# A change to a kernel

A Trainium2 kernel in Tile for eight cores. Each change is traced through the code before it is run; then its result is given, and at the end why.

## The inputs

From the reference program:

~~~python
D_MODEL = 1024
BATCH = 1
SEQ = 256
DEPTH = 2
CHUNK = 64
N_A_LAYERS = max(1, DEPTH // 2)
N_B_LAYERS = DEPTH - N_A_LAYERS
GLA_HEADS = 4
GLA_DK = D_MODEL // 2 // GLA_HEADS
GLA_DV = D_MODEL // GLA_HEADS
GLA_GATE_RANK = 16
GLA_GATE_TAU = 16.0
GLA_HK = GLA_HEADS * GLA_DK
GLA_HV = GLA_HEADS * GLA_DV
GLA_IN = 2 * GLA_HK + 2 * GLA_HV + GLA_GATE_RANK
DIFF_HEADS = 8
DIFF_DH = D_MODEL // (2 * DIFF_HEADS)
DIFF_DV = 2 * DIFF_DH
DIFF_QK = DIFF_HEADS * DIFF_DH
Q_BLOCK = 128
REL_BUCKETS = 32
REL_MAX_DIST = 128
MOE_GROUPS = 4
MOE_EXPERTS_PER_GROUP = 4
MOE_EXPERTS = MOE_GROUPS * MOE_EXPERTS_PER_GROUP
MOE_TOPK = 2
MOE_FF = D_MODEL // 2
DEEPNORM_ALPHA = (2.0 * DEPTH) ** 0.25
DEEPNORM_BETA = (8.0 * DEPTH) ** -0.25
LN_EPS = 1e-5
NEG_INF = -1e30
kernel_name = 'hybrid_gla_diffattn_hmoe_yoco'
_drawn_inputs = setup_float32
def setup_float32(seed: int = 0) -> dict:
    key = jax.random.key(0)
    ks = jax.random.split(key, 24)
    def nrm(k, shape, scale):
        return jax.random.normal(k, shape, jnp.float32) * scale
    D = D_MODEL
    return {
        'x': nrm(ks[0], (BATCH, SEQ, D), 1.0),
        'a_w_in': nrm(ks[1], (N_A_LAYERS, D, GLA_IN), D ** -0.5),
        'a_w_gate2': nrm(ks[2], (N_A_LAYERS, GLA_GATE_RANK, GLA_HK), GLA_GATE_RANK ** -0.5),
        'a_b_gate': nrm(ks[3], (N_A_LAYERS, GLA_HK), 0.1),
        'a_g_norm': 1.0 + nrm(ks[4], (N_A_LAYERS, GLA_HV), 0.02),
        'a_w_out': nrm(ks[5], (N_A_LAYERS, GLA_HV, D), GLA_HV ** -0.5 * DEEPNORM_BETA),
        'kv_w': nrm(ks[6], (D, 2 * DIFF_QK + DIFF_HEADS * DIFF_DV), D ** -0.5),
        'b_w_q': nrm(ks[7], (N_B_LAYERS, D, 2 * DIFF_QK), D ** -0.5),
        'b_lam_q1': nrm(ks[8], (N_B_LAYERS, DIFF_DH), 0.1),
        'b_lam_k1': nrm(ks[9], (N_B_LAYERS, DIFF_DH), 0.1),
        'b_lam_q2': nrm(ks[10], (N_B_LAYERS, DIFF_DH), 0.1),
        'b_lam_k2': nrm(ks[11], (N_B_LAYERS, DIFF_DH), 0.1),
        'b_g_sub': 1.0 + nrm(ks[12], (N_B_LAYERS, DIFF_DV), 0.02),
        'b_w_out': nrm(ks[13], (N_B_LAYERS, DIFF_HEADS * DIFF_DV, D), (DIFF_HEADS * DIFF_DV) ** -0.5 * DEEPNORM_BETA),
        'rel_table': nrm(ks[14], (REL_BUCKETS, DIFF_HEADS), 0.2),
        'moe_w_group': nrm(ks[15], (DEPTH, D, MOE_GROUPS), D ** -0.5),
        'moe_b_group': nrm(ks[16], (DEPTH, MOE_GROUPS), 0.01),
        'moe_w_router': nrm(ks[17], (DEPTH, D, MOE_EXPERTS), D ** -0.5),
        'moe_b_router': nrm(ks[18], (DEPTH, MOE_GROUPS, MOE_EXPERTS_PER_GROUP), 0.01),
        'moe_w_gate': nrm(ks[19], (DEPTH, MOE_EXPERTS, D, MOE_FF), D ** -0.5),
        'moe_w_up': nrm(ks[20], (DEPTH, MOE_EXPERTS, D, MOE_FF), D ** -0.5),
        'moe_w_down': nrm(ks[21], (DEPTH, MOE_EXPERTS, MOE_FF, D), MOE_FF ** -0.5 * DEEPNORM_BETA),
        'ln_g': 1.0 + nrm(ks[22], (DEPTH, 2, D), 0.02),
        'ln_b': nrm(ks[23], (DEPTH, 2, D), 0.02),
    }
def setup_float32(seed=0):
    import zlib
    import numpy as np
    out = dict(_drawn_inputs(seed))
    spreads = {}
    factors = {'a_b_gate': 4.601,
     'a_g_norm': 7.799,
     'b_lam_k1': 8.0,
     'b_lam_q2': 8.0,
     'b_g_sub': 8.0,
     'moe_b_group': 7.457,
     'moe_b_router': 7.872}
    for name, (base, spread) in spreads.items():
        noise = np.random.default_rng([zlib.crc32(name.encode()), seed]).standard_normal(out[name].shape)
        drawn = base * np.exp(spread * noise) if base else spread * noise
        out[name] = jnp.asarray(drawn.astype(out[name].dtype))
    for name, factor in factors.items():
        out[name] = (out[name] * factor).astype(out[name].dtype)
    return out
def setup_inputs():
    return {k: jnp.asarray(v).astype(jnp.bfloat16) for k, v in setup_float32(0).items()}
~~~

## The kernel

This version passes the check below. Parts that the changes do not touch are left out, as marked.

~~~python
import math
import numpy as np
import concourse.bass as bass
from concourse import mybir
BF = mybir.dt.bfloat16
F32 = mybir.dt.float32
I32 = mybir.dt.int32
ALU = mybir.AluOpType
ACT = mybir.ActivationFunctionType
AX = mybir.AxisListType
G = [list(range(8))]
R8 = ("core_a", "core_b", "hbm")
R4 = ("core_a", "core_b")
ALPHA = 4.0 ** 0.25
EPS = 1e-5
LAMBDA_INIT = 0.8 - 0.6 * math.exp(-0.3)
CAPS = (64, 96)
def input_shard_spec():
    return {
        "a_w_gate2": (None, None, R4),
        "a_b_gate": (None, R4),
        "a_g_norm": (None, R8),
        "a_w_out": (None, R8, None),
        "b_w_out": (None, R8, None),
        "rel_table": (None, R8),
        "moe_w_gate": (None, R8, None, None),
        "moe_w_up": (None, R8, None, None),
        "moe_w_down": (None, R8, None, None),
    }
def rel_bucket_of(rel):
    n = abs(rel)
    base = 16 if rel > 0 else 0
    if n < 8:
        return base + n
    large = 8
    for i, edge in enumerate(BUCKET_EDGES):
        if n >= edge:
            large = 9 + i
    return base + min(large, 15)
BUCKET_EDGES = (12, 16, 23, 32, 46, 64, 91)
C_ID, C_TRI, C_PRE, C_PM, C_U, C_CH, C_END = 0, 128, 256, 384, 512, 576, 578
B_E, B_SJ, B_END = 0, 384, 512
def token_key(p):
    return (p // 64) * 16 + p % 16
def pair_key(p):
    return (p // 32) * 16 + p % 16
def row_block():
    p = np.arange(128)
    rows = np.tile(np.concatenate([p, token_key(p), pair_key(p)])[None, :], (128, 1))
    cols = np.stack([p, p // 64 * 64, ((p // 16) % 4) * 32 + token_key(p), p % 16, p % 16 + 16, p // 64, token_key(p), pair_key(p)], 1)
    return np.concatenate([rows, cols], 1).astype(np.float32)
def short_block():
    c = np.zeros((32, B_END), np.float32)
    for idx in range(383):
        c[rel_bucket_of(idx - 255), B_E + idx] = 1.0
    p = np.arange(128)
    c[(p // 16) % 4, B_SJ + p] = 1.0
    return c
def kernel(tc, ins, outs):
# ... lines 60 to 69 left out
    with ExitStack() as es:
# ... lines 71 to 74 left out
        dr = es.enter_context(tc.tile_pool(name="dr", bufs=1, space=bass.MemoryType.DRAM))
        def bank(dt=F32, cols=512):
            return ps.tile([128, cols], dt, name="bank", tag="bank")
        def T(name, shape, dt=BF):
            return sb.tile(shape, dt, name=name)
        def dma(after=None, **kw):
            d = tc.keep_in_program_order(nc.sync.dma_start(**kw))
            for g in after or ():
                tc.add_manual_dep(d.ins, g.ins.name, sync_dep)
            return d
# ... lines 85 to 92 left out
        def load_rw(l, put):
            for part, n in enumerate(("moe_w_group", "moe_w_router")):
                put(out=rwp[part][:, l], in_=ins[n][l].rearrange("(j c h) e -> c j (h e)", j=4, h=2))
# ... lines 96 to 98 left out
        def cmp(dst, src, k, op, mul=None):
            nc.vector.tensor_scalar(dst, src, sca[:, k:k + 1], mul, op0=op, **({} if mul is None else dict(op1=ALU.mult)))
# ... lines 101 to 111 left out
        ident = cst[:, C_ID:C_ID + 128]
# ... lines 113 to 146 left out
        ewd = [[T(f"ewd{l}{e}", [128, 4, 1024]) for e in range(2)] for l in range(2)]
        def moe_pieces(l):
            out_ = []
            for e in range(2):
                for dst, n in ((ewg[l][e], "moe_w_gate"), (ewu[l][e], "moe_w_up")):
                    src = ins[n][l, e].rearrange("(k p) f -> p k f", p=128)
                    for h in range(2):
                        out_.append((dst[:, h * 4:(h + 1) * 4, :], src[:, h * 4:(h + 1) * 4, :]))
            for h in range(2):
                for e in range(2):
                    src = ins["moe_w_down"][l, e].rearrange("(k p) f -> p k f", p=128)
                    out_.append((ewd[l][e][:, :, h * 512:(h + 1) * 512], src[:, :, h * 512:(h + 1) * 512]))
            return out_
        pieces = [moe_pieces(l) for l in range(2)]
        def split(l, at, k):
            dst, src = pieces[l][at]
            pieces[l][at:at + 1] = [(dst[:, :k], src[:, :k]), (dst[:, k:], src[:, k:])]
        split(0, 6, 1)
        split(0, 3, 1)
        def load_pieces(l, n, after=None):
            for _ in range(n):
                dst, src = pieces[l].pop(0)
                dma(after, out=dst, in_=src)
# ... lines 170 to 173 left out
        def load_attn_qk(after=None):
            for i, (src, base) in enumerate(((qw, 0), (qw, 512), (kvw, 0), (kvw, 512))):
                dma(after, out=wqk[:, :, i, :], in_=src[:, :, bass.ds(pid_s * 64 + base, 64)])
        def load_attn_v(after=None):
            dma(after, out=wo[1][:], in_=ins["b_w_out"][0])
            dma(after, out=wav[:], in_=kvw[:, :, bass.ds(pid_s * 128 + 1024, 128)])
# ... lines 180 to 188 left out
        copy_rr = [0]
        def evac(dst, src):
            copy_rr[0] ^= 1
            if copy_rr[0]:
                return nc.vector.tensor_copy(dst, src)
            return nc.scalar.copy(dst, src)
        mm = nc.tensor.matmul
# ... lines 196 to 198 left out
        pinned = tc.keep_in_program_order
        order_dep = mybir.DependencyInfo(mybir.DependencyClass.NoSync, mybir.DependencyReason.DATA)
        def table(f, behind=None):
            a = nc.scalar.activation(scr[:], eps_t[:], f)
            gates["table"] = a
            if behind is None:
                pinned(a)
            else:
                tc.add_manual_dep(a.ins, behind.ins.name, order_dep)
        gates = {}
        def warm(n, after=None):
            b = bank()
            for i in range(n):
                m = pinned(mm(b[:], lhsT=ones_bf[:, 0:128], rhs=ones_bf[:], start=True, stop=True))
                if after is not None and i == 0:
                    tc.add_manual_dep(m.ins, after.ins.name, sync_dep)
# ... lines 215 to 262 left out
        td = dr.tile([128 * 384], BF, name="td")
        skew = td[127:127 + 128 * 383].rearrange("(p f) -> p f", p=128)
        nc.vector.tensor_tensor(kd[:], kp[:, 0:256], ek[:, 0:256], op=ALU.mult)
        S = T("S", [128, 3, 128], F32)
        Sb = T("Sb", [128, 4, 128])
        for c in range(4):
# ... lines 269 to 273 left out
            else:
                nc.vector.scalar_tensor_tensor((S if c < 3 else Sb)[:, c, :], S[:, c - 1, :], dec[:, c:c + 1], sp[:, 0:128],
                                               op0=ALU.mult, op1=ALU.add)
            if c < 3:
                nc.scalar.copy(Sb[:, c, :], S[:, c, :])
        rp = bank()
        for k in range(8):
# ... lines 281 to 283 left out
        sr = T("sr", [128, 256], F32)
        nc.vector.scalar_tensor_tensor(sr[:], rt[:], 1.0, rp[:, 0:256], op0=ALU.add, op1=ALU.mult)
        qT = T("qT", [128, 256])
        qp = bank()
# ... lines 288 to 290 left out
        gnh = T("gnh", [128, 1], F32)
        nc.gpsimd.tensor_scalar(gnh[:], gn[:], 0.5, None, op0=ALU.mult)
        lng = T("lng", [128, 4, 256])
        lnb = T("lnb", [128, 4, 256])
        def ln_params(hf, put):
            for i, dst in enumerate((lng, lnb)):
                b = bank()
                pinned(mm(b[:], lhsT=sht[0:4, B_SJ:B_SJ + 128], rhs=lnp[:, i, hf * 2:hf * 2 + 2, :], start=True, stop=True))
                pinned(put(dst[:, hf * 2:hf * 2 + 2, :].rearrange("p a f -> p (a f)"), b[:]))
# ... lines 300 to 313 left out
        def outproj0():
            b = bank()
            for tt in range(2):
                pinned(mm(b[:, tt:tt + 1], lhsT=osq[:, tt * 128:(tt + 1) * 128], rhs=onesq[:, 0:1], start=True, stop=True))
            pinned(nc.scalar.copy(ssq[:], b[:, 0:2]))
            for t in range(2):
                for hf in range(2):
# ... lines 321 to 323 left out
                    if hf == 0:
                        v_ = pinned(nc.vector.tensor_copy(dst, b[:]))
                    else:
                        a_ = pinned(nc.scalar.copy(dst, b[:]))
            return v_, a_
        ssq = T("ssq", [128, 2], F32)
        ssr = T("ssr", [128, 2], F32)
        cu0 = T("cu0", [128, 2, 64])
        alphaI = T("alphaI", [128, 128], F32)
        nc.vector.tensor_scalar(alphaI[:], ident, ALPHA, None, op0=ALU.mult)
        gbT = T("gbT", [128, 2, 2, 2, 4])
        gbE = T("gbE", [128, 2, 2, 2, 4], F32)
        rwg = T("rwg", [128, 2, 8, 20])
        rc = T("rc", [128, 2, 2, 20], F32)
        nones = T("nones", [128, 128])
        nc.gpsimd.memset(nones[:], -1.0)
        def ln_columns():
            b = bank(BF, 1024)
            for l in range(2):
                for i in range(2):
                    for hf in range(2):
                        c = ((l * 2 + i) * 2 + hf) * 4
                        pinned(nc.tensor.transpose(b[:, c:c + 4], lnp[:, i, 2 * l, hf:256:2], ident[0:4, 0:4]))
                        half = slice(hf * 128, (hf + 1) * 128)
                        pinned(nc.tensor.transpose(b[:, 32 + c:36 + c], lnp[:, i, 2 * l, half], ident[0:4, 0:4]))
            pinned(nc.vector.tensor_copy(gbT[:].rearrange("p l i h j -> p (l i h j)"), b[:, 0:32]))
            pinned(nc.vector.tensor_copy(gbE[:].rearrange("p l i h j -> p (l i h j)"), b[:, 32:64]))
        def norm_evac(l, k, dst, src, on_vector):
            g, b = (gbE[:, l, i, k % 2, k // 2:k // 2 + 1] for i in range(2))
            if on_vector:
                nc.vector.tensor_scalar(dst, src, g, b, op0=ALU.mult, op1=ALU.add)
            else:
                nc.scalar.activation(dst, src, ACT.Identity, scale=g, bias=b)
        def router_prep(l):
            for part, c0, w in ((0, 0, 4), (1, 4, 16)):
                pinned(nc.scalar.copy(rw[:, l, :, c0:c0 + w], rwp[part][:, l].rearrange("c j (h e) -> c (j h) e", h=2)))
            for hf in range(2):
                pinned(nc.vector.tensor_tensor(
                    rwg[:, l].rearrange("p (j h) e -> p h j e", h=2)[:, hf], rw[:, l].rearrange("p (j h) e -> p h j e", h=2)[:, hf],
                    gbT[:, l, 0, hf].unsqueeze(2).to_broadcast([128, 4, 20]), op=ALU.mult))
        def router_consts(l, b):
            pinned(mm(b[:, 20:40], lhsT=ones_bf[0:1, 0:128], rhs=rb[:, l, :], start=True, stop=False))
            for k in range(8):
                pinned(mm(b[:, 20:40], lhsT=gbT[:, l, 1, k % 2, k // 2:k // 2 + 1].to_broadcast([128, 128]), rhs=rw[:, l, k, :],
                          start=False, stop=(k == 7)))
            for k in range(8):
                pinned(mm(b[:, 0:20], lhsT=nones[:], rhs=rwg[:, l, k, :], start=(k == 0), stop=(k == 7)))
        def router_keep(l, b):
            pinned(nc.vector.tensor_copy(rc[:, l].rearrange("p a e -> p (a e)"), b[:, 0:40]))
        own = T("own", [128, 2, 64])
        nc.gpsimd.memset(own[:], 0.0)
        zero = T("zero", [128, 128])
        nc.gpsimd.memset(zero[:], 0.0)
        hi = float(np.float32(ALPHA).astype(ml_dtypes.bfloat16))
        mine = nc.vector.snap(pid_v * 16)
        for part, v in enumerate((hi, ALPHA - hi)):
            for u in range(2):
                nc.vector.tensor_scalar(own[:, part, u * 48:u * 48 + 16], ident[:, bass.ds(mine, 16)], v, None, op0=ALU.mult)
        def residual_x():
            b = pz.tile([128, 512], F32, name="zb")
            pinned(mm(b[:, 0:256], lhsT=zero[:], rhs=ones_bf[:, 0:256], start=True, stop=False))
            for part in range(2):
                for u in range(2):
                    for g in range(4):
                        c0 = (g % 2) * 512 + u * 256
                        pinned(mm(b[g * 32:(g + 1) * 32, 0:256], lhsT=own[:, part, u * 32:u * 32 + 32],
                                  rhs=x_sb[:, g // 2, c0:c0 + 256], start=False, stop=False, tile_position=(0, g * 32)))
            return b
        def residual(res):
            b = pz.tile([128, 512], F32, name="zb")
            pinned(mm(b[:, 0:256], lhsT=alphaI[:], rhs=res, start=True, stop=False))
            return b
        ROWS = ((0, 0), (0, 1), (1, 0), (1, 1))
        HALVES = ((0, 0), (1, 0), (0, 1), (1, 1))
        def to_owner(b, order, mode=0):
            with tc.collective(replica_groups=G, shared_outs=[recv[:], ssr[:]] if mode else [recv[:]], sems=2 if mode else 1) as cc:
                m = 0
                def small(src):
                    return cc.remote_dma_broadcast_einops(
                        ssr[:], src, remote_sem=cc.sems[1], rearrange="R (S i) t -> S (R i) t", sizes=dict(S=8, i=16))
# ... lines 404 to 406 left out
                for k, (t, hf) in enumerate(order):
                    cols = slice(hf * 512, (hf + 1) * 512)
                    n += cc.remote_dma_broadcast_einops(
                        recv[:, t, cols], ybuf[:, t, cols], remote_sem=cc.sems[0],
                        rearrange="R (S i) f -> S (R i) f", sizes=dict(S=8, i=16))
                    if mode == 2 and k == 2:
                        m = small(rstd[:])
                if mode:
# ... lines 415 to 430 left out
            for u in range(2):
                for g in range(4):
                    c0 = (g % 2) * 512 + u * 256
                    lhsT = cu0[:, g // 2, u * 32:u * 32 + 32] if mode else cst[:, C_U + u * 32:C_U + u * 32 + 32]
                    mm(b[g * 32:(g + 1) * 32, 0:256], lhsT=lhsT,
                       rhs=recv[:, g // 2, c0:c0 + 256], start=False, stop=(u == 1), tile_position=(0, g * 32))
# ... lines 437 to 444 left out
        def owner_ln(i, b):
            z = b[:, 0:256]
            nc.scalar.activation(zs[:], z, ACT.Square, accum_out=st2[:, 1:2])
            nc.vector.tensor_scalar(zf[:], z, 1.0, 0.0, op0=ALU.mult, op1=ALU.add, accum_out=st2[:, 0:1])
            warm(2)
            s = bank()
# ... lines 451 to 462 left out
            nc.vector.reciprocal(rs, sd)
            gates["hb"] = nc.vector.scalar_tensor_tensor(hb[:], zu[:], rs, lnb[:, i, :], op0=ALU.mult, op1=ALU.add)
            if i < 3:
                nc.vector.scalar_tensor_tensor(h32[:], zu[:], rs, lnb[:, i, :], op0=ALU.mult, op1=ALU.add)
        hT = T("hT", [128, 2, 128])
        def transpose_h():
            b = bank(BF, 1024)
            for hf in range(2):
                nc.tensor.transpose(b[:, hf * 128:(hf + 1) * 128], hb[:, hf * 128:(hf + 1) * 128], cst[:, C_PM:C_PM + 128])
            gates["hT"] = pinned(nc.vector.tensor_copy(hT[:].rearrange("p h t -> p (h t)"), b[:, 0:256]))
        hall = T("hall", [128, 2, 1024])
        w2 = T("w2", [128, 2, 2], F32)
        cmb = T("cmb", [32, 16], F32)
        lnt2 = T("lnt2", [32, 4], F32)
        sel32 = T("sel32", [128, 32], F32)
        nc.gpsimd.tensor_copy(sel32[:].rearrange("p (t i) -> p t i", t=2), sel[:].rearrange("p (t j i) -> p t j i", t=2, j=4)[:, :, 0, :])
        zb = T("zb", [128, 256])
        router_out = [None, None]
        def norm_route(l, bz):
            i = 2 * l
            z = bz[:, 0:256]
            gates["zb"] = pinned(nc.vector.tensor_scalar(zb[:], z, 1.0, 0.0, op0=ALU.mult, op1=ALU.add, accum_out=st2[:, 0:1]))
            pinned(nc.scalar.activation(zs[:], z, ACT.Square, accum_out=st2[:, 1:2]))
            bt = bank(BF, 1024)
            for hf in range(2):
                pinned(nc.tensor.transpose(bt[:, hf * 128:(hf + 1) * 128], zb[:, hf:256:2], cst[:, C_PM:C_PM + 128]))
            pinned(nc.vector.tensor_copy(hT[:].rearrange("p h t -> p (h t)"), bt[:, 0:256]))
            s = bank()
# ... lines 491 to 508 left out
            u = wk_.tile([32, 20], F32, name="u")
            pinned(nc.vector.scalar_tensor_tensor(u[:], rc[0:32, l, 0], mean2, b[0:32, 0:20], op0=ALU.mult, op1=ALU.add))
            pinned(nc.vector.reciprocal(rs2, sd2))
            lg = wk_.tile([32, 20], F32, name="lg")
            pinned(nc.vector.scalar_tensor_tensor(lg[:], u[:], rs2, rc[0:32, l, 1], op0=ALU.mult, op1=ALU.add))
            pinned(nc.vector.reciprocal(rs, sd))
            gates["hb"] = pinned(nc.vector.tensor_scalar(hb[:], zb[:], mean, rs, op0=ALU.subtract, op1=ALU.mult))
            gm = wk_.tile([32, 8], F32, name="gm")
            ngm, gs, rg, nm, es_, rq = (gm[:, k:k + 1] for k in range(6))
            pinned(nc.vector.tensor_reduce(ngm, lg[:, 0:4], axis=AX.X, op=ALU.max, negate=True))
            with tc.collective(replica_groups=G, shared_outs=[hall[:], w2[:]], sems=2) as cc:
                n = 0
                for t in range(2):
                    n += cc.remote_dma_broadcast_einops(
                        hall[:, t, :], hb[t * 64:(t + 1) * 64, :], remote_sem=cc.sems[0],
                        repeat="R (j i) f -> S (R i) (j f)", sizes=dict(j=4, i=16, f=256))
                ge = wk_.tile([32, 4], F32, name="ge")
                pen = wk_.tile([32, 4], F32, name="pen")
                pinned(nc.vector.tensor_scalar(pen[:], lg[:, 0:4], ngm, 1e30, op0=ALU.add, op1=ALU.mult))
                em = wk_.tile([32, 16], F32, name="em")
                em_ = pinned(nc.vector.tensor_tensor(em[:].rearrange("p (g e) -> p g e", g=4), lg[:, 4:20].rearrange("p (g e) -> p g e", g=4),
                                               pen[:].unsqueeze(2).to_broadcast([32, 4, 4]), op=ALU.add))
                pinned(nc.vector.tensor_reduce(nm, em[:], axis=AX.X, op=ALU.max, negate=True))
                m8 = wk_.tile([32, 8], F32, name="m8")
                pinned(nc.vector.max(m8[:], em[:]))
                ex = wk_.tile([32, 16], F32, name="ex")
                router_out[1] = pinned(nc.scalar.activation(ex[:], em[:], ACT.Exp, bias=nm))
                pinned(nc.scalar.activation(ge[:], lg[:, 0:4], ACT.Exp, bias=ngm, accum_out=gs))
                ex2 = wk_.tile([32, 16], F32, name="ex2")
# ... lines 538 to 541 left out
                if l == 0:
                    warm(6)
                    ln_params(0, nc.scalar.copy)
                    warm(7)
                else:
                    warm(5)
                    warm(3, em_)
                    warm(1, gates["cmb"])
                m = cc.remote_dma_broadcast_einops(
                    w2[:], cmb[:], remote_sem=cc.sems[1],
                    rearrange="R (t i) (S e) -> S (R i) t e", sizes=dict(S=8, t=2, i=16, e=2))
                pinned(nc.vector.scalar_tensor_tensor(zu[:], z, mean, lng[:, i, :], op0=ALU.subtract, op1=ALU.mult))
                pinned(nc.vector.scalar_tensor_tensor(h32[:], zu[:], rs, lnb[:, i, :], op0=ALU.mult, op1=ALU.add))
                cc.wait_inc(cc.sems[0], n, acquire=[hall[:]])
                cc.wait_inc(cc.sems[1], m, acquire=[w2[:]])
        iota = row[:, 1:97]
        posm = T("posm", [128, 4])
        w2h = T("w2h", [128, 4], F32)
        P_ = T("P_", [128, 2, 2 * 96])
        Pw = T("Pw", [128, 2, 2 * 96])
        PwT = T("PwT", [128, 2, 256])
        xe = xT
        hd = T("hd", [128, 2, 4, 128])
        tg = T("tg", [128, 2, 384], F32)
        tu = T("tu", [128, 2, 384], F32)
        ye = T("ye", [128, 2, 1024])
        cnt_f = T("cnt_f", [128, 4], F32)
        cnt_i = T("cnt_i", [1, 1], I32)
        tail = {}
        cnt_src = []
        def moe_round(l, gb0):
            C = CAPS[l]
            two = C <= 64
            it = iota[:, 0:C]
            Pv = P_[:, :, 0:2 * C]
            Pwv = Pw[:, :, 0:2 * C]
            for t in range(2):
                pinned(nc.vector.tensor_tensor(Pv[:, t, :].rearrange("p (e s) -> p e s", e=2), it.unsqueeze(1).to_broadcast([128, 2, C]),
                                               posm[:, 2 * t:2 * t + 2].unsqueeze(2).to_broadcast([128, 2, C]), op=ALU.is_equal))
            nc.vector.tensor_scalar(w2h[:], w2[:].rearrange("p t e -> p (t e)"), 0.5, None, op0=ALU.mult)
            for t in range(2):
                nc.gpsimd.tensor_tensor(Pwv[:, t, :].rearrange("p (e s) -> p e s", e=2), Pv[:, t, :].rearrange("p (e s) -> p e s", e=2),
                                        w2h[:, 2 * t:2 * t + 2].unsqueeze(2).to_broadcast([128, 2, C]), op=ALU.mult)
            nc.vector.tensor_reduce(cnt_f[0:1, 0:1], cnt_src[-1][0:1, 4:6], axis=AX.X, op=ALU.max)
            nc.vector.tensor_copy(cnt_i[:], cnt_f[0:1, 0:1])
            kb = 2
            for q in range(8 // kb):
                b = bank()
                for kk in range(kb):
                    k = q * kb + kk
                    for t in range(2):
                        mm(b[:, kk * 2 * C:(kk + 1) * 2 * C], lhsT=hall[:, t, k * 128:(k + 1) * 128],
                           rhs=Pv[:, t, :], start=(t == 0), stop=(t == 1))
                for kk in range(kb):
                    norm_evac(l, q * kb + kk, xe[:, q * kb + kk, 0:2 * C], b[:, kk * 2 * C:(kk + 1) * 2 * C], q % 2 == 0)
            for e in range(2):
                ws = (ewg[l][e], ewu[l][e])
                gb = gb0 if e == 0 else [bank()[:, 0:4 * C] for _ in ws]
                ks = (0, 2, 1, 3, 4, 6, 5, 7)
                if e == 0:
                    steps = [(i, k, m) for k in ks for i in range(2) for m in range(4)]
                else:
                    steps = [(i, k, m) for i in range(2) for m in range(4) for k in ks]
                for i, k, m in steps:
                    mm(gb[i][:, m * C:(m + 1) * C], lhsT=ws[i][:, k, m * 128:(m + 1) * 128], rhs=xe[:, k, e * C:(e + 1) * C],
                       start=(e == 1 and k == ks[0]), stop=(k == ks[-1] and (e == 1 or m == 3)))
                tgv, tuv = tg[:, e, 0:4 * C], tu[:, e, 0:4 * C]
                nc.scalar.activation(tgv, gb[0], ACT.Tanh, scale=0.5)
                nc.vector.scalar_tensor_tensor(tuv, tgv, 1.0, gb[0], op0=ALU.add, op1=ALU.mult)
                nc.vector.tensor_tensor(hd[:, e, :, 0:C], tuv.rearrange("p (m s) -> p m s", m=4),
                                        gb[1].rearrange("p (m s) -> p m s", m=4), op=ALU.mult)
                if e == 0:
                    b = bank(BF, 1024)
                    if two:
                        for t in range(2):
                            nc.tensor.transpose(b[:, t * 128:(t + 1) * 128], Pwv[:, t, :], ident)
                        nc.scalar.copy(PwT[:, 0, :], b[:, 0:256])
                    else:
                        for ee in range(2):
                            for t in range(2):
                                nc.tensor.transpose(b[0:C, ee * 256 + t * 128:ee * 256 + (t + 1) * 128], Pwv[:, t, ee * C:(ee + 1) * C], ident)
                        nc.scalar.copy(PwT[0:C, :, :].rearrange("p e t -> p (e t)"), b[0:C, 0:512])
            if l == 0:
                ln_params(1, nc.scalar.copy)
            if two:
                for hf in range(2):
                    b = bank()
                    for e in range(2):
                        for m in range(4):
                            mm(b[e * 64:(e + 1) * 64, :], lhsT=hd[:, e, m, 0:C], rhs=ewd[l][e][:, m, hf * 512:(hf + 1) * 512],
                               start=(m == 0), stop=(m == 3))
                    evac(ye[:, 0, hf * 512:(hf + 1) * 512], b[:])
            else:
                for hf in range(2):
                    for e in range(2):
                        b = bank()
                        for m in range(4):
                            mm(b[0:C, :], lhsT=hd[:, e, m, 0:C], rhs=ewd[l][e][:, m, hf * 512:(hf + 1) * 512],
                               start=(m == 0), stop=(m == 3))
                        evac(ye[0:C, e, hf * 512:(hf + 1) * 512], b[0:C, :])
            for hf in range(2):
                for t in range(2):
                    b = bank()
                    cols = slice(hf * 512, (hf + 1) * 512)
                    if two:
                        mm(b[:], lhsT=PwT[:, 0, t * 128:(t + 1) * 128], rhs=ye[:, 0, cols], start=True, stop=True)
                    else:
                        for e in range(2):
                            mm(b[:], lhsT=PwT[0:C, e, t * 128:(t + 1) * 128], rhs=ye[0:C, e, cols], start=(e == 0), stop=(e == 1))
                    tail[t] = evac(ybuf[:, t, cols], b[:])
        def moe_dense(l):
            for t in range(2):
                b = bank(BF, 1024)
                for k in range(8):
                    nc.tensor.transpose(b[:, k * 128:(k + 1) * 128], hall[:, t, k * 128:(k + 1) * 128], ident)
                for k in range(8):
                    norm_evac(l, k, xe[:, k, t * 128:(t + 1) * 128], b[:, k * 128:(k + 1) * 128], t == 0)
            tgd = tg[:].rearrange("p e s -> p (e s)")[:, 0:512]
            tud = tu[:].rearrange("p e s -> p (e s)")[:, 0:512]
            hdd = ye[:, 0, 0:512]
            for t in range(2):
                for e in range(2):
                    gb = []
                    for w in (ewg[l][e], ewu[l][e]):
                        b = bank()
                        for k in range(8):
                            mm(b[:], lhsT=xe[:, k, t * 128:(t + 1) * 128], rhs=w[:, k, :], start=(k == 0), stop=(k == 7))
                        gb.append(b)
                    nc.scalar.activation(tgd, gb[0][:], ACT.Tanh, scale=0.5)
                    nc.vector.scalar_tensor_tensor(tud, tgd, 1.0, gb[0][:], op0=ALU.add, op1=ALU.mult)
                    nc.vector.scalar_tensor_tensor(hdd, tud, w2h[:, 2 * t + e:2 * t + e + 1], gb[1][:], op0=ALU.mult, op1=ALU.mult)
                    b = bank(BF, 1024)
                    for m in range(4):
                        nc.tensor.transpose(b[:, m * 128:(m + 1) * 128], hdd[:, m * 128:(m + 1) * 128], ident)
                    evac(hd[:, e, :, :].rearrange("p m s -> p (m s)"), b[:, 0:512])
                for hf in range(2):
                    b = bank()
                    for e in range(2):
                        for m in range(4):
                            mm(b[:], lhsT=hd[:, e, m, :], rhs=ewd[l][e][:, m, hf * 512:(hf + 1) * 512],
                               start=(e + m == 0), stop=(e + m == 4))
                    evac(hall[:, t, hf * 512:(hf + 1) * 512], b[:])
            nc.gpsimd.tensor_copy(ybuf[:], hall[:])
        def moe(l, loads):
            C = CAPS[l]
            w2f = w2[:].rearrange("p t e -> p (t e)")
            mask = wk_.tile([128, 4], BF, name="mask")
            gb0 = [bank()[:, 0:4 * C] for _ in range(2)]
            for b in gb0:
                pinned(mm(b, lhsT=zero[:], rhs=ones_bf[:, 0:4 * C], start=True, stop=False))
            nc.vector.tensor_scalar(mask[:], w2f, 0.0, None, op0=ALU.is_gt)
            b = bank()
            mm(b[:, 0:2], lhsT=cst[:, C_PRE:C_PRE + 128], rhs=mask[:, 0:2], start=True, stop=True)
            mm(b[:, 2:4], lhsT=cst[:, C_PRE:C_PRE + 128], rhs=mask[:, 2:4], start=True, stop=False)
            mm(b[:, 2:4], lhsT=ones_bf[:, 0:128], rhs=mask[:, 0:2], start=False, stop=True)
            mm(b[:, 4:6], lhsT=ones_bf[:, 0:128], rhs=mask[:, 0:2], start=True, stop=False)
            mm(b[:, 4:6], lhsT=ones_bf[:, 0:128], rhs=mask[:, 2:4], start=False, stop=True)
            pinned(nc.vector.tensor_tensor(posm[:], b[:, 0:4], mask[:], op=ALU.mult))
            cnt_src.append(b)
            warm(1)
            moe_round(l, gb0)
            z = residual(h32[:])
            loads(tuple(tail.values()))
            n = nc.values_load(cnt_i[0:1, 0:1], engines=(mybir.EngineType.PE, mybir.EngineType.DVE, mybir.EngineType.Activation, mybir.EngineType.Pool),
                               min_val=0, max_val=256)
            with tc.If(n > C):
                moe_dense(l)
            nc.scalar.activation(scr[:], ybuf[:, 1, 1023:1024], ACT.Sqrt, bias=eps_t[:], scale=0.0)
            return z
        gs_ = outproj0()
        load_pieces(0, 3, gs_)
        z = residual_x()
        ln_columns()
        router_prep(0)
        to_owner(z, ROWS, 1)
        norm_route(0, z)
# ... lines 718 to 726 left out
        def loads0(g):
            load_pieces(1, 1, g)
            load_rw(1, dma)
            load_attn_v(g)
        z = moe(0, loads0)
        to_owner(z, HALVES)
        owner_ln(1, z)
        transpose_h()
        lt = T("lt", [1, 4], F32)
        lj = T("lj", [1, 2, 64], F32)
        lv = lamv[:].rearrange("p (i two) d -> p i two d", two=2)
        pinned(nc.vector.tensor_tensor(lj[:], lv[:, :, 0, :], lv[:, :, 1, :], op=ALU.mult))
        pinned(nc.vector.tensor_reduce(lt[:, 0:2], lj[:], axis=AX.X, op=ALU.add))
        gs2 = T("gs2", [128, 1], F32)
        pinned(nc.vector.tensor_scalar(gs2[:], gsub[:], 1.0 - LAMBDA_INIT, None, op0=ALU.mult))
        pinned(nc.scalar.activation(lt[:, 0:2], lt[:, 0:2], ACT.Exp))
        pinned(nc.vector.tensor_tensor(lt[:, 3:4], lt[:, 0:1], lt[:, 1:2], op=ALU.subtract))
        pinned(nc.vector.tensor_scalar(lt[:, 2:3], lt[:, 3:4], LAMBDA_INIT, -1.0, op0=ALU.add, op1=ALU.mult))
        lam_t = T("lam_t", [128, 1], F32)
        lam = lam_t[:, 0:1]
        load_pieces(1, 5, (gates["hT"],))
        sb_ = []
        for t in range(2):
            K = 128 * (t + 1)
            for sc in range(2):
                b = bank()
                pinned(mm(b[:, 0:K], lhsT=ident, rhs=Bt[:, 256 - K:256], start=True, stop=False))
                sb_.append(b)
        router_prep(1)
        lb = pz.tile([128, 512], F32, name="zb")
        warm(3)
        pinned(mm(lb[:, 64:65], lhsT=ones32[:], rhs=lt[:, 2:3], start=True, stop=True))
        pinned(nc.vector.tensor_copy(lam_t[:], lb[:, 64:65]))
        hTa = T("hTa", [128, 8, 256])
        with tc.collective(replica_groups=G, shared_outs=[hTa[:]], sems=1) as cc:
            n = cc.remote_dma_broadcast_einops(hTa[:], hT[:].rearrange("p h t -> p (h t)"), remote_sem=cc.sems[0], repeat="R p f -> S p R f")
            cc.wait_inc(cc.sems[0], n, acquire=[hTa[:]])
        hv = hTa[:].rearrange("p r (h j t i) -> p h j t r i", h=2, t=2, j=4)
        def hblk(k):
            return hv[:, k % 2, k // 2]
# ... lines 767 to 780 left out
        vT = T("vT", [128, 256])
        nc.scalar.copy(vT[:], b[:, 0:256])
        b = bank(BF, 1024)
        for t in range(2):
            nc.tensor.transpose(b[:, t * 128:(t + 1) * 128], vT[:, t * 128:(t + 1) * 128], ident)
        vb = b
        wT = T("wT", [128, 3, 128])
        obs = [None, None]
        def heads(t):
            obs[t] = [bank(), bank()]
            for ob in obs[t]:
                for kk in range(t + 1):
                    pinned(mm(ob[:, 0:128], lhsT=va[:, kk, :], rhs=wT[:, t + kk, :], start=(kk == 0), stop=(kk == t)))
        for t in (1, 0):
            for sc in range(2):
                K = 128 * (t + 1)
# ... lines 797 to 800 left out
        for t in (1, 0):
            K = 128 * (t + 1)
            bs = sb_[2 * t:2 * t + 2]
            st = wk_.tile([128, 6], F32, name="st")
            pb = wk_.tile([128, 512], BF, name="pb")
            for sc in range(2):
                nc.vector.tensor_reduce(st[:, sc:sc + 1], bs[sc][:, 0:K], axis=AX.X, op=ALU.max, negate=True)
                last_exp = nc.scalar.activation(pb[:, sc * K:(sc + 1) * K], bs[sc][:, 0:K], ACT.Exp,
                                                bias=st[:, sc:sc + 1], accum_out=st[:, 2 + sc:3 + sc])
            nc.vector.reciprocal(st[:, 4:6], st[:, 2:4])
            dg = wk_.tile([128, 2, 128], BF, name="dg")
            nc.vector.tensor_scalar(dg[:, 0, :], ident, st[:, 4:5], None, op0=ALU.mult)
            last_dg = nc.vector.tensor_scalar(dg[:, 1, :], ident, st[:, 5:6], lam, op0=ALU.mult, op1=ALU.mult)
            if t == 1:
                va_copy = nc.vector.tensor_copy(va[:].rearrange("p t v -> p (t v)"), vb[:, 0:256])
                tc.add_manual_dep(va_copy.ins, last_dg.ins.name, order_dep)
            b = bank()
            for kk in range(t + 1):
                for sc in range(2):
                    mm(b[:, kk * 128:(kk + 1) * 128], lhsT=pb[:, sc * K + kk * 128:sc * K + (kk + 1) * 128], rhs=dg[:, sc, :],
                       start=(sc == 0), stop=(sc == 1))
            if t == 1:
                nc.vector.tensor_copy(wT[:, 1:3, :].rearrange("p a b -> p (a b)"), b[:, 0:K])
            else:
                tb0 = b
            if t == 1:
# ... lines 827 to 831 left out
        def rows(t):
            cols = slice(t * 128, (t + 1) * 128)
            pinned(nc.vector.tensor_scalar(og[:, cols], obs[t][0][:, 0:128], gs2[:, 0:1], None, op0=ALU.mult))
            if t == 1:
                pinned(nc.scalar.activation(osq[:, cols], obs[t][1][:, 0:128], ACT.Square))
            else:
                pinned(nc.vector.tensor_copy(osc[:], obs[t][1][:, 0:128]))
                pinned(nc.vector.tensor_tensor(osq[:, cols], osc[:], osc[:], op=ALU.mult))
        def project(t, hf):
            b = outs1[t, hf] = bank()
            pinned(mm(b[:], lhsT=og[:, t * 128:(t + 1) * 128], rhs=wo[1][:, hf * 512:(hf + 1) * 512], start=True, stop=True))
        def keep(t, hf, put):
            return pinned(put(ybuf[:, t, hf * 512:(hf + 1) * 512], outs1[t, hf][:]))
# ... lines 845 to 848 left out
        project(1, 1)
        g0 = keep(1, 0, nc.scalar.copy)
        rows(0)
        g1 = keep(1, 1, nc.scalar.copy)
        project(0, 0)
        for t in (1, 0):
# ... lines 855 to 857 left out
        pinned(nc.scalar.activation(rsd[:], sb2[:, 0:2], ACT.Sqrt, bias=eps_t[:]))
        keep(0, 1, nc.scalar.copy)
        gs_ = (pinned(nc.vector.reciprocal(rstd[:], rsd[:])),)
        router_keep(1, lb)
# ... lines 862 to 872 left out
        parts = [(t, slice(c * 512, (c + 1) * 512), slice(t * 64 + c * 32, t * 64 + c * 32 + 32)) for t in range(2) for c in range(2)]
        with tc.collective(replica_groups=G, shared_outs=[hall[:]], sems=4) as cc:
            ns = [cc.remote_dma_broadcast_einops(
                hall[:, t, cols], hb[rows, :], remote_sem=cc.sems[k],
                repeat="R (j i) f -> S (R i) (j f)", sizes=dict(j=2, i=16, f=256)) for k, (t, cols, rows) in enumerate(parts)]
            for k, (t, cols, rows) in enumerate(parts):
                cc.wait_inc(cc.sems[k], ns[k], acquire=[hall[:, t, cols]])
        for k, (t, cols, rows) in enumerate(parts):
            (nc.sync if k % 2 == 0 else nc.scalar).dma_start(out=ov[t][:, cols], in_=hall[:, t, cols])
~~~

## The check

Each version is built for the chip and then run in the instruction-level simulator with its race detector on. The run must end, and the outputs must be finite and agree with the reference within bounds. A version can fail by a data race, a semaphore race, a deadlock, NaN or inf, wrong values, a read of memory that it has not written, or a refusal by the build. The simulator fills memory that was never written with NaN and refuses most reads of bytes that still belong to an earlier tile. Tile gives a tile its slot at its first write; tiles of one tag take their slots in the order in which the code first writes them, while other ready work may be reordered; a deadlock over slots is found when the kernel is built.

## Change 1, to the kernel above

~~~diff
--- before.py
+++ after.py
@@ -557,43 +557,70 @@
         iota = row[:, 1:97]
         posm = T("posm", [128, 4])
         w2h = T("w2h", [128, 4], F32)
-        P_ = T("P_", [128, 2, 2 * 96])
-        Pw = T("Pw", [128, 2, 2 * 96])
-        PwT = T("PwT", [128, 2, 256])
+        S = 128
+        posf = T("posf", [128, 4], F32)
+        iotaR = T("iotaR", [128, CAPS[1]])
+        P_ = T("P_", [128, 2, S])
+        Pw = T("Pw", [128, 2, S])
+        Pk = T("Pk", [128, 2, S])
+        Pwk = T("Pwk", [128, 2, S])
+        Pwb = T("Pwb", [128, 2, CAPS[1]])
+        PwT = T("PwT", [128, 256])
+        nc.gpsimd.tensor_scalar(iotaR[:], iota, -1.0, float(CAPS[1] + 1), op0=ALU.mult, op1=ALU.add)
+        nc.gpsimd.memset(Pk[:], 0.0)
+        nc.gpsimd.memset(Pwk[:], 0.0)
         xe = xT
         hd = T("hd", [128, 2, 4, 128])
         tg = T("tg", [128, 2, 384], F32)
         tu = T("tu", [128, 2, 384], F32)
-        ye = T("ye", [128, 2, 1024])
+        ye = T("ye", [128, 1024])
         cnt_f = T("cnt_f", [128, 4], F32)
         cnt_i = T("cnt_i", [1, 1], I32)
         tail = {}
         cnt_src = []
         def moe_round(l, gb0):
             C = CAPS[l]
-            two = C <= 64
-            it = iota[:, 0:C]
-            Pv = P_[:, :, 0:2 * C]
-            Pwv = Pw[:, :, 0:2 * C]
-            for t in range(2):
-                pinned(nc.vector.tensor_tensor(Pv[:, t, :].rearrange("p (e s) -> p e s", e=2), it.unsqueeze(1).to_broadcast([128, 2, C]),
-                                               posm[:, 2 * t:2 * t + 2].unsqueeze(2).to_broadcast([128, 2, C]), op=ALU.is_equal))
-            nc.vector.tensor_scalar(w2h[:], w2[:].rearrange("p t e -> p (t e)"), 0.5, None, op0=ALU.mult)
-            for t in range(2):
-                nc.gpsimd.tensor_tensor(Pwv[:, t, :].rearrange("p (e s) -> p e s", e=2), Pv[:, t, :].rearrange("p (e s) -> p e s", e=2),
-                                        w2h[:, 2 * t:2 * t + 2].unsqueeze(2).to_broadcast([128, 2, C]), op=ALU.mult)
-            nc.vector.tensor_reduce(cnt_f[0:1, 0:1], cnt_src[-1][0:1, 4:6], axis=AX.X, op=ALU.max)
-            nc.vector.tensor_copy(cnt_i[:], cnt_f[0:1, 0:1])
+            n_src = cnt_src[-1][:, 4:6]
+            iw = (iota[:, 0:C], iotaR[:])
+            if l == 0:
+                it = iota[:, 0:C]
+                for t in range(2):
+                    pinned(nc.vector.tensor_tensor(P_[:, t, :].rearrange("p (e s) -> p e s", e=2), it.unsqueeze(1).to_broadcast([128, 2, C]),
+                                                   posm[:, 2 * t:2 * t + 2].unsqueeze(2).to_broadcast([128, 2, C]), op=ALU.is_equal))
+                nc.vector.tensor_scalar(w2h[:], w2[:].rearrange("p t e -> p (t e)"), 0.5, None, op0=ALU.mult)
+                for t in range(2):
+                    nc.gpsimd.tensor_tensor(Pw[:, t, :].rearrange("p (e s) -> p e s", e=2), P_[:, t, :].rearrange("p (e s) -> p e s", e=2),
+                                            w2h[:, 2 * t:2 * t + 2].unsqueeze(2).to_broadcast([128, 2, C]), op=ALU.mult)
+                nc.vector.tensor_reduce(cnt_f[0:1, 0:1], n_src[0:1], axis=AX.X, op=ALU.max)
+                nc.vector.tensor_copy(cnt_i[:], cnt_f[0:1, 0:1])
+            else:
+                for t in range(2):
+                    pinned(nc.vector.tensor_scalar(Pk[:, t, 0:C], iw[0], posf[:, 2 * t:2 * t + 1], None, op0=ALU.is_equal))
+                    pinned(nc.vector.scalar_tensor_tensor(Pk[:, t, S - C:S], iw[1], posf[:, 2 * t + 1:2 * t + 2], Pk[:, t, S - C:S],
+                                                          op0=ALU.is_equal, op1=ALU.add))
+                nc.vector.tensor_copy(cnt_f[:, 0:2], n_src)
+                nc.vector.tensor_scalar(w2h[:], w2[:].rearrange("p t e -> p (t e)"), 0.5, None, op0=ALU.mult)
+                for t in range(2):
+                    for e in range(2):
+                        k = 2 * t + e
+                        nc.gpsimd.tensor_scalar(Pwk[:, t, 0:C] if e == 0 else Pwb[:, t, :], iw[e], posf[:, k:k + 1], w2h[:, k:k + 1],
+                                                op0=ALU.is_equal, op1=ALU.mult)
+                    nc.gpsimd.tensor_tensor(Pwk[:, t, S - C:S], Pwk[:, t, S - C:S], Pwb[:, t, :], op=ALU.add)
+                nc.gpsimd.tensor_tensor(cnt_f[0:1, 2:3], cnt_f[0:1, 0:1], cnt_f[0:1, 1:2], op=ALU.add)
+                nc.gpsimd.tensor_scalar(cnt_f[0:1, 2:3], cnt_f[0:1, 2:3], float(C - S), None, op0=ALU.add)
+                nc.gpsimd.tensor_tensor(cnt_f[0:1, 3:4], cnt_f[0:1, 0:1], cnt_f[0:1, 1:2], op=ALU.max)
+                nc.gpsimd.tensor_tensor(cnt_i[:], cnt_f[0:1, 2:3], cnt_f[0:1, 3:4], op=ALU.max)
+            Pv, Pwv = (P_, Pw) if l == 0 else (Pk, Pwk)
             kb = 2
             for q in range(8 // kb):
                 b = bank()
                 for kk in range(kb):
                     k = q * kb + kk
                     for t in range(2):
-                        mm(b[:, kk * 2 * C:(kk + 1) * 2 * C], lhsT=hall[:, t, k * 128:(k + 1) * 128],
+                        mm(b[:, kk * S:(kk + 1) * S], lhsT=hall[:, t, k * 128:(k + 1) * 128],
                            rhs=Pv[:, t, :], start=(t == 0), stop=(t == 1))
                 for kk in range(kb):
-                    norm_evac(l, q * kb + kk, xe[:, q * kb + kk, 0:2 * C], b[:, kk * 2 * C:(kk + 1) * 2 * C], q % 2 == 0)
+                    norm_evac(l, q * kb + kk, xe[:, q * kb + kk, 0:S], b[:, kk * S:(kk + 1) * S], q % 2 == 0)
             for e in range(2):
                 ws = (ewg[l][e], ewu[l][e])
                 gb = gb0 if e == 0 else [bank()[:, 0:4 * C] for _ in ws]
@@ -603,51 +630,42 @@
                 else:
                     steps = [(i, k, m) for i in range(2) for m in range(4) for k in ks]
                 for i, k, m in steps:
-                    mm(gb[i][:, m * C:(m + 1) * C], lhsT=ws[i][:, k, m * 128:(m + 1) * 128], rhs=xe[:, k, e * C:(e + 1) * C],
+                    mm(gb[i][:, m * C:(m + 1) * C], lhsT=ws[i][:, k, m * 128:(m + 1) * 128], rhs=xe[:, k, e * (S - C):e * (S - C) + C],
                        start=(e == 1 and k == ks[0]), stop=(k == ks[-1] and (e == 1 or m == 3)))
                 tgv, tuv = tg[:, e, 0:4 * C], tu[:, e, 0:4 * C]
                 nc.scalar.activation(tgv, gb[0], ACT.Tanh, scale=0.5)
                 nc.vector.scalar_tensor_tensor(tuv, tgv, 1.0, gb[0], op0=ALU.add, op1=ALU.mult)
-                nc.vector.tensor_tensor(hd[:, e, :, 0:C], tuv.rearrange("p (m s) -> p m s", m=4),
+                if l == 0:
+                    hv_ = hd[:, e, :, 0:C]
+                else:
+                    hv_ = hd[:, e, :, e * (S - C):e * (S - C) + C]
+                    t4 = tuv.rearrange("p (m s) -> p m s", m=4)
+                    nc.vector.scalar_tensor_tensor(t4, iw[e].unsqueeze(1).to_broadcast([128, 4, C]), cnt_f[:, e:e + 1], t4,
+                                                   op0=ALU.is_le, op1=ALU.mult)
+                nc.vector.tensor_tensor(hv_, tuv.rearrange("p (m s) -> p m s", m=4),
                                         gb[1].rearrange("p (m s) -> p m s", m=4), op=ALU.mult)
                 if e == 0:
                     b = bank(BF, 1024)
-                    if two:
-                        for t in range(2):
-                            nc.tensor.transpose(b[:, t * 128:(t + 1) * 128], Pwv[:, t, :], ident)
-                        nc.scalar.copy(PwT[:, 0, :], b[:, 0:256])
-                    else:
-                        for ee in range(2):
-                            for t in range(2):
-                                nc.tensor.transpose(b[0:C, ee * 256 + t * 128:ee * 256 + (t + 1) * 128], Pwv[:, t, ee * C:(ee + 1) * C], ident)
-                        nc.scalar.copy(PwT[0:C, :, :].rearrange("p e t -> p (e t)"), b[0:C, 0:512])
+                    for t in range(2):
+                        nc.tensor.transpose(b[:, t * 128:(t + 1) * 128], Pwv[:, t, :], ident)
+                    nc.scalar.copy(PwT[:], b[:, 0:256])
             if l == 0:
                 ln_params(1, nc.scalar.copy)
-            if two:
-                for hf in range(2):
-                    b = bank()
-                    for e in range(2):
-                        for m in range(4):
-                            mm(b[e * 64:(e + 1) * 64, :], lhsT=hd[:, e, m, 0:C], rhs=ewd[l][e][:, m, hf * 512:(hf + 1) * 512],
-                               start=(m == 0), stop=(m == 3))
-                    evac(ye[:, 0, hf * 512:(hf + 1) * 512], b[:])
-            else:
-                for hf in range(2):
-                    for e in range(2):
-                        b = bank()
-                        for m in range(4):
-                            mm(b[0:C, :], lhsT=hd[:, e, m, 0:C], rhs=ewd[l][e][:, m, hf * 512:(hf + 1) * 512],
-                               start=(m == 0), stop=(m == 3))
-                        evac(ye[0:C, e, hf * 512:(hf + 1) * 512], b[0:C, :])
+            for hf in range(2):
+                b = bank()
+                for e in range(2):
+                    for m in range(4):
+                        w = ewd[l][e][:, m, hf * 512:(hf + 1) * 512]
+                        if l == 0:
+                            mm(b[e * 64:(e + 1) * 64, :], lhsT=hd[:, e, m, 0:C], rhs=w, start=(m == 0), stop=(m == 3))
+                        else:
+                            mm(b[:], lhsT=hd[:, e, m, :], rhs=w, start=(e == 0 and m == 0), stop=(e == 1 and m == 3))
+                evac(ye[:, hf * 512:(hf + 1) * 512], b[:])
             for hf in range(2):
                 for t in range(2):
                     b = bank()
                     cols = slice(hf * 512, (hf + 1) * 512)
-                    if two:
-                        mm(b[:], lhsT=PwT[:, 0, t * 128:(t + 1) * 128], rhs=ye[:, 0, cols], start=True, stop=True)
-                    else:
-                        for e in range(2):
-                            mm(b[:], lhsT=PwT[0:C, e, t * 128:(t + 1) * 128], rhs=ye[0:C, e, cols], start=(e == 0), stop=(e == 1))
+                    mm(b[:], lhsT=PwT[:, t * 128:(t + 1) * 128], rhs=ye[:, cols], start=True, stop=True)
                     tail[t] = evac(ybuf[:, t, cols], b[:])
         def moe_dense(l):
             for t in range(2):
@@ -658,7 +676,7 @@
                     norm_evac(l, k, xe[:, k, t * 128:(t + 1) * 128], b[:, k * 128:(k + 1) * 128], t == 0)
             tgd = tg[:].rearrange("p e s -> p (e s)")[:, 0:512]
             tud = tu[:].rearrange("p e s -> p (e s)")[:, 0:512]
-            hdd = ye[:, 0, 0:512]
+            hdd = ye[:, 0:512]
             for t in range(2):
                 for e in range(2):
                     gb = []
@@ -696,7 +714,7 @@
             mm(b[:, 2:4], lhsT=ones_bf[:, 0:128], rhs=mask[:, 0:2], start=False, stop=True)
             mm(b[:, 4:6], lhsT=ones_bf[:, 0:128], rhs=mask[:, 0:2], start=True, stop=False)
             mm(b[:, 4:6], lhsT=ones_bf[:, 0:128], rhs=mask[:, 2:4], start=False, stop=True)
-            pinned(nc.vector.tensor_tensor(posm[:], b[:, 0:4], mask[:], op=ALU.mult))
+            pinned(nc.vector.tensor_tensor(posm[:] if l == 0 else posf[:], b[:, 0:4], mask[:], op=ALU.mult))
             cnt_src.append(b)
             warm(1)
             moe_round(l, gb0)
@@ -745,6 +763,8 @@
         lam_t = T("lam_t", [128, 1], F32)
         lam = lam_t[:, 0:1]
         load_pieces(1, 5, (gates["hT"],))
+        nc.gpsimd.memset(hd[:, 0, :, CAPS[1]:], 0.0)
+        nc.gpsimd.memset(hd[:, 1, :, 0:128 - CAPS[1]], 0.0)
         sb_ = []
         for t in range(2):
             K = 128 * (t + 1)
~~~

### Trace

1. Hunks, in order.
 - Tile declarations: the name `S` becomes 128. `posf`, `iotaR`, `Pk`, `Pwk`, `Pwb` are new. `P_`, `Pw`, `PwT`, `ye` shrink. Three early gpsimd instructions are added.
 - `moe_round` head: layer 0 is kept. Layer 1 builds `Pk`/`Pwk` with expert 0 from the left and expert 1 from the right, copies two counts to `cnt_f[:, 0:2]` and forms `cnt_i` on gpsimd. The gather uses width S.
 - Expert part: `xe` slices at `e * (S - C)`, a mask multiply for layer 1, one `PwT`, one `ye` bank per half.
 - `moe_dense`: `hdd = ye[:, 0:512]`.
 - `moe`: positions go to `posm` or `posf`.
 - After `load_pieces(1, 5, ...)`: two memsets of `hd` margins.

2. Does `S = 128` break the earlier tile `S`? The printed uses of the tile, `S[:, c - 1, :]` and `nc.scalar.copy(Sb[:, c, :], S[:, c, :])`, run inline above the rebinding. `sizes=dict(S=8, ...)` is a keyword. `moe_round` reads S at call time, when it is 128. No printed line reads the tile afterwards.

3. Space: per partition, the old tiles are 768 + 768 + 1024 + 4096 = 6656 bytes. The new ones are 16 + 192 + 4·512 + 384 + 512 + 2048 = 5200. The sum shrinks.

4. Are the reversed indices right? `iota = row[:, 1:97]` holds 1..96, since the row block starts with arange(128). `iotaR = -iota + 97` is 96, 95, ..., 1, exact in bf16. Expert 1 writes columns S-C = 32 to 127, and column 32+j carries 96-j. Position 1 therefore falls at column 127, position 2 at 126, position 96 at 32. Expert 0 position p falls at p-1. Position 0 (unselected, through `b[:, 0:4]` times `mask`) matches neither, as both ranges have minimum 1.

5. Who writes every column of `Pk` before the gather? The gpsimd memset covers 0:128. The first tensor_scalar writes 0:96. Then scalar_tensor_tensor reads and writes 32:128 in place, so 96:128 adds to zero and 32:96 adds to expert 0's hits. Equal output and input patterns involve no shifted overlap. Both t trips do this in their own slice. Layer 1 alone uses `Pk`, so no stale hit can remain. The Vector inputs all start at partition 0, so the quadrant hazard the Trainium skill describes for Vector instructions does not arise.

6. The same for `Pwk`: memset, then gpsimd tensor_scalar writes 0:96 for e=0 and `Pwb[:, t, :]` for e=1, then the add over 32:128. The scalars `posf[:, k:k+1]` and `w2h[:, k:k+1]` are both F32, one dtype. All operands are SBUF, as gpsimd requires. Each core reads only partitions it wrote, and Tile orders the access to `w2h`, written on Vector.

7. `posf`: for l=1 the pinned tensor_tensor in `moe` writes all four columns before `moe_round` reads them; for l=0 `posm` is written and read. F32 out from PSUM F32 times bf16 mask loses nothing.

8. Counts: `n_src = cnt_src[-1][:, 4:6]` comes from a matmul with 128 columns of ones, so every partition holds n0 and n1. The copy to `cnt_f[:, 0:2]` is therefore defined on 128 partitions, as the per-partition mask scalars need. PSUM is read only by Vector here; gpsimd receives SBUF values. The bank is freed after this copy, which precedes the gather banks in code, as did the former reduce. No later bank is needed for it to run, so no slot cycle appears.

9. Does the guard reject overlap? `cnt_i = max(n0 + n1 - 32, max(n0, n1))`, compared with C = 96. It triggers at n0+n1 > 128 or either count above 96. Below that, columns 0..n0-1 and 128-n1..127 are disjoint. Example: 60 and 68 gives 96, not greater; the ranges end at 59 and start at 60. Could the value exceed `max_val=256`? That needs n0+n1 above 288; the mean on 256 tokens, top 2 of 16 experts, two experts per core is 64. The value is never negative, as the second term is a count. `cnt_i` is written on Pool from F32 whole numbers, so conversion is exact, and Tile orders the loads after it.

10. Gather: two k per bank give 256 columns, within 512 F32. Groups are closed one after another: t=0 starts, t=1 adds. `xe[:, k, 0:128]` is written in full. Expert reads are 0:96 and 32:128 for l=1; for l=0, S-C = 64, so 0:64 and 64:128, as before. `xe` is `xT`; its allocation is left out, but 192 columns were used before and dense uses 256.

11. Expert 0 also sees expert 1's tokens in columns up to 95. Does that leak into the output? `t4` is multiplied by `iota <= cnt_f[:, 0:1]`, zero beyond n0; for e=1 by `iotaR <= cnt_f[:, 1:2]`, where column 32+j has position 96-j. Thus `hd` is zero outside each expert's own range. Values before masking are finite, since unselected `xe` columns equal the norm bias, so zero times them is zero. The broadcast [128, 4, 96] matches `t4`; `gb[1]` is the only PSUM operand of the following multiply.

12. Down projection, l=1: `lhsT=hd[:, e, m, :]` now reads 128 columns. Expert 0 writes 0:96, expert 1 writes 32:128. The remainders 96:128 and 0:32 come from the new memsets, `hd[:, 0, :, 96:]` and `hd[:, 1, :, 0:32]`. These stand after `moe(0, ...)`, hence after round 0's reads and the dense branch's writes, which Tile orders by access. No printed write to `hd` intervenes before round 1. One accumulation group runs (0,0) through (1,3), start once, stop once. Two experts add into the same bank, with one of them zero in every row.

13. Scatter: `Pwv[:, t, :]` is 128 wide, transposed to `PwT[:, t*128:...]` with slot on partitions. `PwT` by `ye[:, cols]` contracts over 128 slots, all written by the evac of `b[:]`. Unused slots have zero weight and finite rows. Layer 0 keeps its 64-row halves and fills 128 rows.

14. Dense: `hdd` is 512 of 1024 columns of `ye`, same extent. `tgd`/`tud` still fit. `w2h` is written in both branches. If dense runs for l=1, it rewrites `hd` after round 1 and never needs the zero margins again.

15. Neighbours: `iotaR` depends only on `row`, whose loading is left out, though `iota` already depended on it. The pinned Vector instructions wait on the Pool memset of `Pk`, which waits on nothing. The extra Pool work has no dependency on later results, so no wait cycle arises.

16. Weighing: no fault followed from any place. The riskiest access is the full-width read of `hd[:, e, m, :]`, closed by the two memsets together with the `is_le` masks; second is column overlap, closed by the term `float(C - S)` in the count. What remains open is builder acceptance of Pool compare instructions with pointer scalars, on which nothing printed tells against the change. The forecast is that the version passes.

Verdict before the run: it passes the check (chance of passing: 83 in 100).

### Result

The version was refused by the build.

~~~text
AssertionError: tensor_tensor on nc.gpsimd: max with in0 dt.float32, in1 dt.float32 and out dt.float32 has no Pool-engine datapath: with a floating-point out the Pool engine runs only pow, or add, subtract and mult on floating-point inputs (neuron-cc: NCC_IBIR766 "the Pool engine only supports pow/add/subtract/mult for float TensorTensor", or NCC_IXCG966 / NCC_IXCG083 when in0 is a 32- or 64-bit integer); use nc.vector.tensor_tensor
~~~

## Trying a fix

The message refuses a Pool `tensor_tensor` whose operation is max, with both inputs and the out F32. In layer 1's branch of `moe_round` that is `nc.gpsimd.tensor_tensor(cnt_f[0:1, 3:4], cnt_f[0:1, 0:1], cnt_f[0:1, 1:2], op=ALU.max)`; the change added it to form the larger of the two counts. With a float out, a Pool `tensor_tensor` runs only pow, add, subtract and mult. The line after it is the same slip: it takes max of two F32 elements into the I32 tile `cnt_i`, so its out dtype is not the one named, but its operation is. A repair can form both maxima on an engine that runs max in `tensor_tensor`, without changing the guard. Vector does, as the message advises, and layer 0's branch already writes `cnt_i` there from F32. The Pool adds above are permitted and stay.

~~~diff
--- before.py
+++ after.py
@@ -609,6 +609,6 @@
                 nc.gpsimd.tensor_tensor(cnt_f[0:1, 2:3], cnt_f[0:1, 0:1], cnt_f[0:1, 1:2], op=ALU.add)
                 nc.gpsimd.tensor_scalar(cnt_f[0:1, 2:3], cnt_f[0:1, 2:3], float(C - S), None, op0=ALU.add)
-                nc.gpsimd.tensor_tensor(cnt_f[0:1, 3:4], cnt_f[0:1, 0:1], cnt_f[0:1, 1:2], op=ALU.max)
-                nc.gpsimd.tensor_tensor(cnt_i[:], cnt_f[0:1, 2:3], cnt_f[0:1, 3:4], op=ALU.max)
+                nc.vector.tensor_tensor(cnt_f[0:1, 3:4], cnt_f[0:1, 0:1], cnt_f[0:1, 1:2], op=ALU.max)
+                nc.vector.tensor_tensor(cnt_i[:], cnt_f[0:1, 2:3], cnt_f[0:1, 3:4], op=ALU.max)
             Pv, Pwv = (P_, Pw) if l == 0 else (Pk, Pwk)
             kb = 2
~~~

Both maxima now run on Vector, on SBUF operands that start at partition 0, and the guard keeps its value. The new risk is one Vector wait on Pool for `cnt_f[0:1, 2:3]`. Pool's chain needs only `posf`, `w2h` and the copied counts, all written earlier on Vector, so no cycle closes. No tile or bank is added. A second fault may still be hidden in code the build had not reached, such as the masks or the full-width down projection, but none was found. Chance of passing: 85 in 100.

The patched version passed the check.

The pass confirms that the build takes both maxima on Vector; neither line was tried alone, and nothing ran on a chip. The patch cures the fault. It gives up Pool as the place of the maxima and adds a Vector wait on Pool, which forming the sum on Vector too would avoid. The forecast's "needs only `posf`, `w2h` and the copied counts" is false: Pool's earlier instructions also read `iota`, `iotaR` and `Pwk`.

## Why change 1 failed

The rule comes from the message: a `tensor_tensor` operation on Pool has to exist there for the dtypes of its operands, and a float maximum does not.

Before the change the kernel took this maximum with `nc.vector.tensor_reduce`, so the Pool rule did not reach it. Whether the second maximum, into the I32 tile, would be refused by itself was not run.

On a chip. The build refuses this version, so no program exists and nothing reaches a chip.

The trace in hindsight. Step 9 quoted the max, checked its arithmetic and the I32 conversion, and never asked whether Pool has max for float operands. Step 8 stopped at "gpsimd receives SBUF values", which settles the memory and not the op. Step 16 named only Pool compares with pointer scalars as open and treated the lack of a contrary rule as support.

The printed code showed the engine, `ALU.max` and the F32 tile, and the replaced line did its maximum on Vector. The printed Pool `tensor_tensor` in the old `moe_round` used only mult, so max was new there.

Step 12's "one of them zero in every row" is guaranteed only when `cnt_i` is at most 96, since beyond that the ranges can overlap before the dense branch rewrites the result. Step 14's claim that dense "rewrites `hd` after round 1" is sound for the margins. The Pool compares of step 6 also stand in the patched version, which passed.

To carry over. When a change moves arithmetic to the Pool engine, check each `tensor_tensor` op against the operand dtypes as well as the memory: by this message a float out permits only pow, add, subtract and mult there, so a float `tensor_tensor` max belongs on Vector.
